# A change to a kernel

A Trainium2 kernel in raw Bass. Each change is traced through the code before it is run; then its result is given, and at the end why.

## The inputs

From the reference program:

~~~python
D_MODEL = 1024
BATCH = 1
SEQ = 512
DEPTH = 2
HEAD_DIM = 64
MLA_HEADS = 6
MLA_NOPE = 64
MLA_ROPE = 32
MLA_V = 64
MLA_Q_LORA = 256
MLA_KV_LORA = 128
NSA_HEADS = 6
NSA_KV_HEADS = 2
NSA_GROUP = NSA_HEADS // NSA_KV_HEADS
NSA_BRANCHES = 3
CMP_LEN = 32
CMP_STRIDE = 16
CMP_HIDDEN = 128
SEL_LEN = 64
SEL_TOPK = 16
WINDOW = 512
SB_HEADS = 4
D_MIX = MLA_HEADS * MLA_V + NSA_HEADS * HEAD_DIM + SB_HEADS * HEAD_DIM
D_FF = 2816
ROPE_THETA = 500000.0
PARTIAL_ROT = HEAD_DIM // 4
Q_BLOCK = 128
EPS = 1e-6
NEG_INF = -1e30
FORCE_SCORE = 1e4
NSA_KV_W = NSA_KV_HEADS * HEAD_DIM
IN_WIDTHS = (MLA_Q_LORA, MLA_KV_LORA, MLA_ROPE,
             NSA_HEADS * HEAD_DIM,
             NSA_KV_W, NSA_KV_W, NSA_KV_W, NSA_KV_W, NSA_KV_W, NSA_KV_W,
             NSA_HEADS * NSA_BRANCHES,
             SB_HEADS * HEAD_DIM, SB_HEADS * HEAD_DIM, SB_HEADS * HEAD_DIM)
D_IN = sum(IN_WIDTHS)
DEPTH_2 = 1
CHUNK = 128
GM_GROUPS = 8
GM_GROUP_DIM = 64
WINDOW_2 = 128
Q_HEADS = 8
def setup_inputs(seed=0):
    out = dict(first_inputs(seed))
    for name, value in second_inputs(seed + 1).items():
        if name != "x":
            out[name + "_2"] = value
    return out
def setup_inputs(seed=0):
    import zlib
    import numpy as np
    out = dict(_drawn_inputs(seed))
    spreads = {}
    factors = {'mla_q_norm': 5.514,
     'mla_kv_norm': 4.479,
     'nsa_gate_bias': 4.326,
     'nsa_cmp_pos_k': 8.0,
     'ffn2_norm': 2.926,
     'attn_norm_g_2': 3.288,
     'gm_v_norm_g_2': 6.896,
     'gm_b_spatial_2': 6.128,
     'attn_sinks_2': 61.112,
     'ffn_norm_g_2': 2.679,
     'router_group_b_2': 3.308,
     'router_expert_b_2': 32.913}
    for name, (base, spread) in spreads.items():
        noise = np.random.default_rng([zlib.crc32(name.encode()), seed]).standard_normal(out[name].shape)
        drawn = base * np.exp(spread * noise) if base else spread * noise
        out[name] = __import__('jax').numpy.asarray(drawn.astype(out[name].dtype))
    for name, factor in factors.items():
        out[name] = (out[name] * factor).astype(out[name].dtype)
    return out
~~~

## The kernel

This version passes the check below. Parts that the changes do not touch are left out, as marked.

~~~python
from contextlib import ExitStack
import numpy as np
import concourse.bass as bass
from concourse import mybir
ALU = mybir.AluOpType
ACT = mybir.ActivationFunctionType
AX = mybir.AxisListType
F32 = mybir.dt.float32
F32R = mybir.dt.float32r
P = 128
S = 512
D = 1024
KC = D // P
# ... lines 14 to 16 left out
DEPTH = 2
D_FF = 2816
FS = 256
# ... lines 20 to 129 left out
P_LOAD, Q_LOAD = (14, 15, 16, 18), 17
# ... lines 131 to 147 left out
XF = 512
# ... lines 149 to 157 left out
def build(nc, a, out):
    with ExitStack() as ctx:
        def sb(name, shape):
            return ctx.enter_context(nc.sbuf_tensor(name, shape, F32))
        def sem(name):
            return ctx.enter_context(nc.semaphore(name))
        const = sb("const", [P, _CN])
        def cst(name, rows=P, lo=0, hi=None):
            c0, c1 = _CONST[name]
            return const[0:rows, c0 + lo:(c1 if hi is None else c0 + hi)]
        ident = cst("ident")
        x_T = sb("x_T", [P, KC, S])
        place_of = {"h_T": nc.sbuf_base}
        h_T = sb("h_T", [P, KC, S])
        place_of["o_T"] = nc.sbuf_base
        o_T = sb("o_T", [P, KC, S])
        place_of["weights"] = nc.sbuf_base
        slot = [sb(f"weights{s}", [P, 2048]) for s in range(3)]
        place_of["hid"] = nc.sbuf_base
        hid = sb("hid", [P, 4, S])
        place_of["exp_tile"] = nc.sbuf_base
        et = sb("exp_tile", [P, 2, S])
        rt = sb("recip_tile", [P, S])
        place_of["lora"] = nc.sbuf_base
        lora = sb("lora", [P, 4, S])
        place_of["rstd"] = nc.sbuf_base
        rstd = sb("rstd", [P, S])
        place_of["arena"] = nc.sbuf_base
        arena = sb("arena", [P, 18000])
        place_of["probs"] = nc.sbuf_base
        probs = sb("probs", [P, 3, S])
# ... lines 189 to 217 left out
        eps = sb("eps", [P, 1])
        rstd_T = sb("rstd_T", [P, TB])
        eps_sq = sb("eps_sq", [P, 1])
        g_both = sb("g_both", [P, 2, KC])
        slot_ids = ctx.enter_context(nc.sbuf_tensor("slot_ids", [P, NX, 2], mybir.dt.int32))
        off = [0]
        def view(*dims):
            n = int(np.prod(dims))
            v = arena[:, off[0]:off[0] + n]
            off[0] += n
            if len(dims) == 2:
                v = v.rearrange("p (a b) -> p a b", b=dims[1])
            return v
# ... lines 231 to 238 left out
        sk_T = view(2, S)
        sv = view(TB, 256)
        pairs, pos_at, cmp_in = [], [], []
        for _ in range(2):
            first = off[0]
            pairs.append(view(2, S))
# ... lines 245 to 252 stand in the diff
        v2 = view(TB, P)
        sig_a_at = off[0]
        sig_a = view(KC, S)
        sig_b = arena[:, 0:KC * S].rearrange("p (a b) -> p a b", b=S)
        bias_t = view(8, 256)
# ... lines 258 to 268 stand in the diff
        xhid = probs[:, 0, :]
        sig = rt[:, :]
        logit_T = rt[0:20, :]
        y_slot = [probs_T, et]
        x_rows = h_tok
        y_got = arena[:, 0:8 * D].rearrange("p (j d) -> p j d", d=D)
        g_fin = arena[:, 16384:16384 + D]
        def split_at(name, shape, region, first=0):
            return nc.alloc_sbuf_tensor_at(name, shape, F32R, offset=place_of[region] + 4 * first)
        sums = probs_T[:, 0, :]
        gated = [probs[:, c, :] for c in range(2)]
        gated2 = [probs[:, 2, :], rt[:, :]]
        mix_sq = [arena[:, 10240 + S * c:10240 + S * (c + 1)] for c in range(4)]
        mix_sq += [arena[:, 14336 + S * c:14336 + S * (c + 1)] for c in range(4)]
        ffn_sq = [h_T[:, c, :] for c in range(KC)]
        route_sq = [probs[:, c, :] for c in range(3)] + [probs_T[:, c, :] for c in range(2)]
        route_sq += [et[:, c, :] for c in range(2)] + [arena[:, 17408:17920]]
        h_hi = split_at("h_hi", [P, KC, S], "arena")
        h_lo = split_at("h_lo", [P, KC, S], "arena", 4096)
# ... lines 288 to 293 left out
        mix_h = [split_at("mix_h_hi", [P, KC, S], "o_T"), split_at("mix_h_lo", [P, KC, S], "h_T")]
# ... lines 295 to 299 left out
        x_lo = {"g": [split_at(f"xg_lo{j}", [P, XG], "arena", 4096 * j) for j in range(2)],
                "u": [split_at(f"xu_lo{j}", [P, XG], "arena", 8192 + 4096 * j) for j in range(2)],
                "d": [split_at(f"xd_lo{j}", [P, XG], "weights", 4096 * j) for j in range(2)]}
        x_hi = {"g": [split_at(f"xg_hi{j}", [P, XG], "arena", 4096 * j + XG) for j in range(2)],
                "u": [split_at(f"xu_hi{j}", [P, XG], "arena", 8192 + 4096 * j + XG) for j in range(2)],
                "d": [split_at("xd_hi0", [P, XG], "weights", XG), split_at("xd_hi1", [P, XG], "hid")]}
        mine_hi = [split_at(f"mine_hi{q}", [P, KC, P], "h_T", 2 * D * q) for q in range(2)]
# ... lines 307 to 313 stand in the diff
        ab_hi2 = split_at("ab_hi2", [P, 4, S], "h_T")
        ab_hi = [ab_hi0[:, c, :] for c in range(3)] + [ab_hi1[:, :]] + [ab_hi2[:, c, :] for c in range(4)]
        ab_lo = split_at("ab_lo", [P, KC, S], "arena", ab_at)
        merged_hi = split_at("merged_hi", [P, KC, S], "o_T")
        merged_lo = split_at("merged_lo", [P, KC, S], "arena", sig_a_at)
        o_hi = split_at("o_hi", [P, KC, S], "h_T")
# ... lines 320 to 322 left out
        LOAD_COLS = [KC * w for w in (256, 224, 256, 256, 256, 256, 128, 256, 256, 256)]
        acc = [ctx.enter_context(nc.psum_tensor(f"acc{i}", [P, S], F32)) for i in range(2)]
        score = [ctx.enter_context(nc.psum_tensor(f"score{i}", [P, S], F32)) for i in range(4)]
        turn = [ctx.enter_context(nc.psum_tensor(f"turn{i}", [P, S], F32)) for i in range(2)]
# ... lines 327 to 343 left out
        acc_full = sem("acc_full")
        acc_free = [sem(f"acc_free{i}") for i in range(2)]
        x_final = sem("x_final")
        squared = sem("squared")
        summed = sem("summed")
        ssq_full = sem("ssq_full")
        rstd_ready = sem("rstd_ready")
        h_ready = sem("h_ready")
# ... lines 352 to 357 left out
        h_hi_ready = sem("h_hi_ready")
        h_split = sem("h_split")
# ... lines 360 to 400 left out
        ws_loaded = sem("ws_loaded")
# ... lines 402 to 406 left out
        sec_hi_ready = sem("sec_hi_ready")
        sec_split = sem("sec_split")
# ... lines 409 to 460 left out
        def full_at(l, base, n):
            return at(l, TLF, base + n + 1)
# ... lines 463 to 486 left out
        def s3(s, c, n):
            return slot[s][:, 0:c * n].rearrange("p (c n) -> p c n", n=n)
        SECOND = ([("u", 0), ("u", 256), ("v", 0), ("v", 256), ("q", 0), ("q", 256), ("kv", 0)]
                  + [("gate", c) for c in range(0, 2048, 256)]
                  + [("pa", 0), ("pa", 512), ("pb", 0), ("pb", 512)]
# ... lines 492 to 499 stand in the diff
                 + [("sv", c, None) for c in range(4)]
                 + [("gate", c, 7 + c // 2) for c in range(6, 16)]
                 + [("pa", c, 15 + c // 4) for c in range(8)]
                 + [("pb", c, 17 + c // 4) for c in range(8)]
# ... lines 504 to 507 left out
        T2 = {(n, i): j for j, (n, i, _) in enumerate(SEC_T)}
        LAST2 = {ld: j for j, (_, _, ld) in enumerate(SEC_T) if ld is not None}
# ... lines 510 to 512 left out
        def _(sp):
# ... lines 514 to 516 left out
            def params():
                sp.dma_start(const[:, 256:_CN], a["const"][:, 256:_CN]).then_inc(const_loaded, 16)
                with nc.allow_non_contiguous_dma(reason="small parameter vectors, once"):
# ... lines 520 to 535 left out
                    sp.dma_start(gbias[:, :, :],
                                 a["nsa_gate_bias"].partition_broadcast(P)).then_inc(params_loaded, 16)
# ... lines 538 to 565 left out
            def mix_loads(l):
                wi = w_in[l]
                def cols(s, c0, n, at_=0, w=256):
                    sp.dma_start(s3(s, KC, w)[:, :, at_:at_ + n], wi[:, :, c0:c0 + n]).then_inc(w_loaded[s], 16)
                for n in range(NLM):
# ... lines 571 to 623 left out
                    else:
                        sp.dma_start(s3(s, 2, D), w_out[l][:, 6:8, :]).then_inc(w_loaded[s], 16)
            for l in range(DEPTH):
                ffn(l, 0)
                mix_loads(l)
                ffn(l, 1)
            L = DEPTH
            sp.wait_ge(x_final, KC * (3 * DEPTH + 1))
            sp.dma_start(ws_n, a["gm_w_spatial_2"][0].rearrange("g t s -> t g s")).then_inc(ws_loaded, 16)
            sp.dma_start(gv, a["gm_v_norm_g_2"][0].partition_broadcast(P)).then_inc(ws_loaded, 16)
            for n, (name, c0) in enumerate(SECOND):
                s = n % 3
                if n < 3:
                    sp.wait_ge(w_split[s], slices_at(L, 0, 0))
                else:
                    sp.wait_ge(acc_full, full_at(L, 0, LAST2[n - 3] + 1))
                if name == "q":
                    for c in range(2):
                        for g in range(2):
# ... lines 643 to 654 left out
            sp.wait_ge(acc_full, full_at(L, 0, T2["wo", KC - 1] + 1))
            sp.dma_start(g_fin, a["final_norm_g_2"].partition_broadcast(P)).then_inc(gfin_loaded, 16)
# ... lines 657 to 699 left out
        L = DEPTH
# ... lines 701 to 745 left out
        def swa_info(n):
            h, i = SWA_UNITS[n]
            g, c = h // 4, h % 4
            lo = max(0, i - 1)
# ... lines 750 to 759 left out
        def _(pe):
# ... lines 761 to 777 left out
            def slices(l, ph):
                base, gub = (B1, B2)[ph], ph * 2 * NSL
                def half(sl, w):
# ... lines 781 to 786 left out
                    hi, lo = [t[:, :].rearrange("p (c n) -> p c n", n=FS) for t in (w_hi[w], w_lo[w])]
                    def chunk(c, kc):
                        cols = slice(c * P, (c + 1) * P)
# ... lines 790 to 809 left out
                def down(sl, par, last):
# ... lines 811 to 813 left out
                    hi, lo = [t[:, :].rearrange("p (c n) -> p c n", n=D) for t in (w_hi[tile], w_lo[tile])]
                    for c in range(KC):
                        pe.wait_ge(acc_free[c % 2], at(l, TL // 2, base // 2 + sl * (KC // 2) + c // 2 + 1))
                        cols = slice(c * P, (c + 1) * P)
# ... lines 818 to 894 left out
            def mix(l):
# ... lines 896 to 1020 left out
                def out_first(c):
# ... lines 1022 to 1027 left out
                    for kc in range(6):
                        cols = slice(kc * 256 + (c % 2) * P, kc * 256 + (c % 2) * P + P)
                        hi, lo = out_hi[j % 2][:, cols], out_lo[P_LOAD[j] % 3][:, cols]
# ... lines 1031 to 1064 left out
            pe.sem_inc(acc_free[0], 1)
            pe.sem_inc(acc_free[1], 1)
            pe.sem_inc(acc_full, 1)
# ... lines 1068 to 1075 left out
            for c in range(KC):
                if c % 2 == 0:
                    pe.wait_ge(x_loaded[c // 2], 16)
                if c >= 2:
                    pe.wait_ge(x_final, c - 1)
                for b in range(TB):
                    m = nc.tensor.transpose(turn[c % 2][:, b * P:(b + 1) * P], x_in[:, b, c * P:(c + 1) * P], ident)
                m.then_inc(xt_full, 1)
            for l in range(DEPTH):
                slices(l, 0)
                if l == 0:
# ... lines 1087 to 1102 stand in the diff
                    if j >= 2:
                        pe.wait_ge(htok_ready, j - 1)
                    for c in range(4):
                        m = nc.tensor.transpose(turn[j % 2][:, c * P:(c + 1) * P],
# ... lines 1107 to 1113 stand in the diff
            def chunk_of(ps, ld, width, col, hi, lo, kcs, n_k, ready=None, sem_=h_split):
                for kc in kcs:
                    if ready is not None:
                        pe.wait_ge(sem_, ready + kc + 1)
                    m = three_parts(ps, ld, slice(kc * width + col, kc * width + col + P), hi(kc), lo(kc),
                                    kc == 0, kc == n_k - 1)
                return m
            def tokens_of(ps, ld, col, n, blocks):
                for j, b in enumerate(blocks):
                    cols = slice(b * P, (b + 1) * P)
                    for kc in range(KC):
                        m = three_parts(ps[:, j * n:(j + 1) * n], ld, slice(kc * 256 + col, kc * 256 + col + n),
                                        mix_h[0][:, kc, cols], mix_h[1][:, kc, cols], kc == 0, kc == KC - 1, tokens=True)
                return m
            def normed(t):
                return lambda kc: t[:, kc, :]
# ... lines 1130 to 1136 stand in the diff
                n = T2["sv", i]
                ps = acc_wait(L, 0, n)
                if i == 0:
                    pe.wait_ge(vn_ready, 1)
                mm(ps[:, :].rearrange("p (b t) -> p b t", t=P), cst("group_rows", 8, i * P, (i + 1) * P),
# ... lines 1142 to 1147 left out
                m.then_inc(acc_full, 1)
# ... lines 1149 to 1195 left out
            for n, (name, i, ld) in enumerate(SEC_T):
                if name == "sv":
                    continue
                if name == "gate":
                    if i == 0:
                        sliding_and_gates()
# ... lines 1202 to 1208 stand in the diff
                    pe.wait_ge(rstd_ready, 3 * L + 3)
                    for b in range(TB):
                        m = nc.tensor.transpose(turn[1][:, b * P:(b + 1) * P], rstd[:, b * P:(b + 1) * P], ident)
                    m.then_inc(rstd_turned, 1)
# ... lines 1213 to 1219 left out
                if ld is not None:
                    pe.wait_ge(sec_split, ld + 1)
# ... lines 1222 to 1237 left out
                elif name == "route":
                    for kc in range(KC):
                        if kc == 2:
                            pe.wait_ge(summed, 3 * L + 3)
                            mm(turn[0][:, :], cst("ones"), route_sq[0], start=True, stop=False)
                            pe.wait_ge(squared, (3 * L + 2) * KC + KC)
                            mm(turn[0][:, :], cst("ones"), route_sq[KC - 1], start=False, stop=True).then_inc(ssq_full, 1)
                        pe.wait_ge(h_ready, KC * 2 + kc + 1)
# ... lines 1246 to 1269 left out
            def gate_or_up(t, bank, n, q):
                for j in range(2):
                    pe.wait_ge(x_lo_ready[t], n * 2 + j + 1)
                    hi, lo = (w[t][j][:, :].rearrange("p (c f) -> p c f", f=XF) for w in (x_hi, x_lo))
# ... lines 1274 to 1284 left out
            def down_x(n, extra=None):
                pe.wait_ge(xhid_split, n + 1)
                pe.wait_ge(yslot_ready, n + 1)
                for j in range(2):
# ... lines 1289 to 1293 left out
                    hi, lo = (w[t][j][:, :].rearrange("p (c d) -> p c d", d=D) for w in (x_hi, x_lo))
                    for c in range(2):
                        for hf in range(2):
                            cols = slice(hf * S, (hf + 1) * S)
# ... lines 1298 to 1345 left out
        def _(act):
            fn = nc.scalar.activation
            def split_weights(l, ph, w, sl, tile=None):
# ... lines 1349 to 1351 left out
                fn(w_hi[tile][:, :], slot[w][:, :], ACT.Copy).then_inc(w_hi_ready[w], 1)
            def split_mix(l, n):
                dmas = NSL + sum(MIX_DMAS[n % 3:n + 1:3])
                act.wait_ge(w_loaded[n % 3], at(l, 16 * SLOT_DMAS[n % 3], 16 * dmas))
                if n >= 2:
                    act.wait_ge(acc_full, mix_full(l, LAST_TICKET[n - 2] + 1))
                w = LOAD_COLS[n]
                fn(mix_w[n % 2][0][:, 0:w], slot[n % 3][:, 0:w], ACT.Copy).then_inc(mix_w_hi_ready, 1)
            def split_second(n):
                s = n % 3
# ... lines 1362 to 1387 stand in the diff
                act.drain()
                fn(rstd[:, :], rstd[:, :], ACT.Exp, scale=-0.5).then_inc(rstd_ready, 1)
            def enter(k, sq, hi, first_gate=None):
                for c in range(KC):
                    if first_gate is not None and c == first_gate[2]:
                        split_weights(*first_gate[0:2], 0, 0)
                    act.wait_ge(x_final, k * KC + c + 1)
                    fn(hi[:, c, :], x_T[:, c, :], ACT.Copy, scale=gains[:, bass.ds(k, 1), c:c + 1][:, 0, :]
                       ).then_inc(h_hi_ready, 1)
                    fn(sq[c], x_T[:, c, :], ACT.Square).then_inc(squared, 1)
            def norm(k):
                for c in range(KC):
                    act.wait_ge(x_final, k * KC + c + 1)
                    fn(h_T[:, c, :], x_T[:, c, :], ACT.Square).then_inc(squared, 1)
                row_scale(k)
            def slices(l, ph):
                gub, fb = ph * 2 * NSL, (F1, F2)[ph]
                def step(sl):
# ... lines 1406 to 1410 left out
                    if later:
                        if not isinstance(sl, int) or sl >= 2:
                            act.wait_ge(acc_full, full_at(l, fb, (sl - 1) * KC))
# ... lines 1414 to 1418 left out
                    for c in range(2):
                        fn(et[:, c, :], gated[c], ACT.Tanh, scale=0.5).then_inc(sig_ready, 1)
# ... lines 1421 to 1426 left out
            def attend(l, per, u0, n_units, info, fr, fbase, head0, dest, sink):
                def exps(n):
# ... lines 1429 to 1436 left out
                    if sink:
                        m = fn(stats[:, 3, st:st + 1], sinks[:, u["h"]:u["h"] + 1], ACT.Exp,
                               bias=stats[:, 0, st:st + 1])
# ... lines 1440 to 1466 left out
            def mix(l):
                split_mix(l, 1)
                row_scale(l * 3 + 1)
                for n, (name, i, ld, who) in enumerate(MIX):
                    if who == "act":
# ... lines 1472 to 1477 left out
                        elif name in ("vsw", "sv"):
                            t, _ = EVAC[name, i]
                            for j in range(2):
                                cols = slice(j * 256, (j + 1) * 256)
# ... lines 1482 to 1579 left out
            def sliding_and_gates():
                u0 = L * NU
                def exps(n):
# ... lines 1583 to 1587 left out
                    fn(stats[:, 3, st:st + 1], sinks[:, u["h"]:u["h"] + 1], ACT.Exp,
                       bias=stats[:, 0, st:st + 1]).then_inc(exp_ready, 1)
# ... lines 1590 to 1602 left out
                def gate_out(g):
                    n = T2["gate", g]
                    act.wait_ge(acc_full, full_at(L, 0, n + 1))
# ... lines 1606 to 1608 left out
                    fn((sig_a if g < 8 else sig_b)[:, g % 8, :], acc[n % 2][:, :], ACT.Tanh, scale=0.5
                       ).then_inc(acc_free[n % 2], 1)
# ... lines 1611 to 1614 left out
                for n in range(NSW):
# ... lines 1616 to 1620 left out
                    if n == SV_STEP:
                        for c in range(4):
                            act.wait_ge(ab_ready, 4)
                            fn(ab_hi[c], ab_T[:, c, :], ACT.Copy).then_inc(ab_hi_ready, 1)
# ... lines 1625 to 1628 left out
                for c in range(4, 8):
                    fn(ab_hi[c], ab_T[:, c, :], ACT.Copy).then_inc(ab_hi_ready, 1)
            TANH_AT = {("u", 1): (0,), ("u", 2): (1,), ("u", 3): (2,), ("v", 0): (3,), ("v", 3): (4,), ("q", 0): (5,),
                       ("q", 1): (6,), ("q", 2): (7,)}
# ... lines 1633 to 1644 stand in the diff
                    elif name == "q":
                        m = fn(q2[:, i, :], ps, ACT.Copy, scale=HD ** -0.5)
                    elif name == "k":
                        m = fn(k2, ps, ACT.Copy)
                    elif name == "vtok":
                        m = fn(v2.rearrange("p a b -> p (a b)"), ps, ACT.Copy)
                    m.then_inc(acc_free[n % 2], 1)
# ... lines 1652 to 1655 left out
                if name == "k":
# ... lines 1657 to 1659 left out
                    fn(lnst[:, 3, :], lnst[:, 2, :], ACT.Exp, scale=-0.5).then_inc(ln_rstd, 1)
                if name == "pb":
                    act.wait_ge(merged_ready, i + 1)
                    fn(merged_hi[:, i, :], sig_a[:, i, :], ACT.Copy).then_inc(merged_hi_ready, 1)
                if name == "route":
                    k = 3 * L + 2
                    for c in range(KC):
                        act.wait_ge(x_final, k * KC + c + 1)
                        fn(route_sq[c], x_T[:, c, :], ACT.Square).then_inc(squared, 1)
                        fn(h_T[:, c, :], x_T[:, c, :], ACT.Copy, scale=gains[:, k, c:c + 1]).then_inc(h_ready, 1)
# ... lines 1670 to 1674 left out
                    for j in range(2 * TB):
                        act.wait_ge(htok_full, j + 1)
                        fn(h_tok[:, j // 2, (j % 2) * S:(j % 2 + 1) * S], turn[j % 2][:, :], ACT.Copy,
                           scale=rstd_T[:, j // 2:j // 2 + 1]).then_inc(htok_ready, 1)
# ... lines 1679 to 1747 left out
            for n in range(2 * TB):
                act.wait_ge(x_turned, n + 1)
                fn(x_rows[:, n // 2, (n % 2) * S:(n % 2 + 1) * S], turn[n % 2][:, :], ACT.Copy).then_inc(xtok_ready, 1)
            for b in range(TB):
                act.wait_ge(fin_pre, b + 1)
                fn(y_got[:, 2 * b + 1, :], y_got[:, 2 * b, :], ACT.Square, accum_out=fin[:, 0, b:b + 1])
                if b % 2 == 1:
# ... lines 1755 to 1758 left out
                    fn(fin[:, 2, two], fin[:, 1, two], ACT.Exp, scale=-0.5).then_inc(fin_rstd, 1)
        @block.vector
        def _(dve):
            V = nc.vector
            def split_weights(l, ph, w, sl, tile=None, half=None):
                tile = w if tile is None else tile
                cols = slice(0, 2048) if half is None else slice(1024 * half, 1024 * half + 1024)
# ... lines 1766 to 1769 left out
            def split_mix(l, n, half=None):
                dve.wait_ge(mix_w_hi_ready, at(l, N_SPLIT, n + 1))
                cols = slice(0, LOAD_COLS[n]) if half is None else slice(1024 * half, 1024 * half + 1024)
                m = V.tensor_tensor(mix_w[n % 2][1][:, cols], slot[n % 3][:, cols], mix_w[n % 2][0][:, cols],
                                    ALU.subtract)
                if half != 0:
                    m.then_inc(mix_w_split, 1)
            def low(l, nth, c):
                hi, lo = mix_h if nth == 1 else (h_hi, h_lo)
# ... lines 1779 to 1784 stand in the diff
                for c in range(2, n):
                    dve.drain()
                    m = V.tensor_tensor(out, out, sq[c], ALU.add)
                m.then_inc(summed, 1)
            def window_row():
# ... lines 1790 to 1792 left out
                V.tensor_tensor(rrow, turn[1][0:8, 0:384], cst("window_row", rows=8), ALU.add).then_inc(relrow_ready, 1)
# ... lines 1794 to 1797 left out
            def slices(l, ph):
                base, gub = (F1, F2)[ph], ph * 2 * NSL
                def gate(sl):
                    if isinstance(sl, int) and sl == 0:
                        dve.wait_ge(rstd_ready, l * 3 + 2 * ph + 1)
# ... lines 1803 to 1813 left out
                def hidden(sl, par, parts=range(3)):
                    for part in parts:
# ... lines 1816 to 1822 left out
                        else:
                            V.tensor_tensor(hid_lo[:, 2 * par:2 * par + 2, :], et[:, :, :],
                                            hid_hi[:, 2 * par:2 * par + 2, :], ALU.subtract).then_inc(hid_done, 2)
                entering = (l, 1) if ph == 0 else (l + 1, 0) if l + 1 < DEPTH else None
                def down(sl, last=False, chunks=range(KC)):
                    for c in chunks:
                        dve.wait_ge(acc_full, full_at(l, base, sl * KC + c + 1))
                        V.scalar_tensor_tensor(x_T[:, c, :], acc[c % 2][:, :], 0.25, x_T[:, c, :],
# ... lines 1831 to 1838 stand in the diff
                        down(sl - 2)
                    hidden(sl - 1, 1 - par)
                    split_weights(l, ph, 1, sl)
                    split_weights(l, ph, 2, sl - 1)
                    gate(sl)
# ... lines 1844 to 1850 left out
                def between(c):
                    down(NSL - 2, chunks=(c,))
                    if c < 2:
                        if ph == 1:
                            split_weights(l, ph, 2, NSL - 1, tile=ph, half=c)
                    elif c < 5:
                        hidden(NSL - 1, 0, (c - 2,))
                    elif c < 7 and ph == 0:
# ... lines 1859 to 1864 stand in the diff
                    between(c)
                down(NSL - 1, True)
            def attend(l, per, u0, n_units, info, sink):
                def maxima(n):
# ... lines 1869 to 2114 left out
            V.memset(eps[:, :], EPS).then_inc(eps_ready, 1)
            for c in range(KC):
                dve.wait_ge(xt_full, c + 1)
                V.tensor_copy(x_T[:, c, :], turn[c % 2][:, :]).then_inc(x_final, 1)
                dve.drain()
            for l in range(DEPTH):
# ... lines 2121 to 2124 left out
                            split_weights(l, 0, 0, 0)
                else:
                    low(l, 0, KC - 1)
                add_squares(l * 3, ffn_sq, KC - 1)
# ... lines 2129 to 2166 stand in the diff
                    dve.drain().then_inc(x_final, 1)
            norm_both()
            gx = [u_T[:, c, :] for c in range(4)] + [vtok[:, b, :] for b in range(TB)]
            def gelu_in(j):
                x, t = gx[j], gelu_t[j % 2][:, :]
# ... lines 2172 to 2197 left out
            def scale_v():
                dve.wait_ge(ln_rstd, 1)
                dve.wait_ge(ws_loaded, 32)
# ... lines 2201 to 2267 left out
            for n, (name, i, ld) in enumerate(SEC_T):
# ... lines 2269 to 2273 left out
                if name in ("pa", "pb", "wo", "routet"):
                    dve.wait_ge(acc_full, full_at(L, 0, n + 1))
                if name == "pa":
                    V.scalar_tensor_tensor(sig_a[:, i, :], sig_a[:, i, :], 1.0, ps[:, :], ALU.add, ALU.mult
                                           ).then_inc(acc_free[n % 2], 1)
                elif name == "pb":
                    dve.drain()
                    V.scalar_tensor_tensor(gv, sig_b[:, i, :], 1.0, ps[:, :], ALU.add, ALU.mult
                                           ).then_inc(acc_free[n % 2], 1)
                    dve.drain()
                    V.tensor_tensor(sig_a[:, i, :], sig_a[:, i, :], gv, ALU.add).then_inc(merged_ready, 1)
                    if i >= 1:
                        merged_low(i - 1)
                for j in IN_AT.get((name, i), ()):
                    gelu_at(j)
                for j in OUT_AT.get((name, i), ()):
# ... lines 2290 to 2297 stand in the diff
                    V.scalar_tensor_tensor(x_T[:, i, :], ps[:, :], 0.5, x_T[:, i, :], ALU.mult, ALU.add
                                           ).then_inc(acc_free[n % 2], 1)
                    dve.drain().then_inc(x_final, 1)
                    if i >= 2:
                        dve.wait_ge(squared, (3 * L + 2) * KC + i)
                        m = V.tensor_tensor(route_sq[0], route_sq[0], route_sq[i - 1], ALU.add)
                        if i == KC - 1:
                            m.then_inc(summed, 1)
                elif name == "route":
                    dve.wait_ge(rstd_ready, 3 * L + 3)
                    dve.wait_ge(acc_full, full_at(L, 0, n + 1))
                    V.tensor_tensor(logit_T, ps[0:20, :], rstd[0:20, :], ALU.mult).then_inc(acc_free[n % 2], 1)
# ... lines 2310 to 2312 left out
                elif name == "rank":
# ... lines 2314 to 2325 left out
                    dve.wait_ge(acc_full, full_at(L, 0, n + 1))
# ... lines 2327 to 2329 left out
                    m.then_inc(acc_free[n % 2], 1)
# ... lines 2331 to 2483 left out
~~~

## The check

Each version is built for the chip and then run in the instruction-level simulator with its race detector on. The run must end, and the outputs must be finite and agree with the reference within bounds. A version can fail by a data race, a semaphore race, a deadlock, NaN or inf, wrong values, a read of memory that it has not written, or a refusal by the build. The simulator fills memory that was never written with NaN and refuses most reads of bytes that still belong to an earlier tile.

## Change 1, to the kernel above

~~~diff
--- before.py
+++ after.py
@@ -245,8 +245,7 @@
             pos_at.append(view(16, 2)[:, :, 0])
             cmp_in.append(first)
         assert cmp_in[1] + 2 * S + 31 + 16 * 30 < 18000
-        off[0] = 0
-        u_T = view(4, S)
+        off[0] = 2048
         vtok = view(TB, S)
         q2 = view(4, S)
         k2 = view(S)
@@ -258,11 +257,12 @@
         gv = view(S)
         ab_at = off[0]
         ab_T = view(8, S)
+        u_T = ab_T[:, 0:4, :]
         assert off[0] <= 18000, off[0]
         ws_T = et[:, :, :].rearrange("p a (b c) -> p (a b) c", c=P)
         ws_n = probs_T[:, :, :].rearrange("p a (b c) -> p (a b) c", c=P)
         rrow = rx[0:8, :, :, :].rearrange("p a b c -> p (a b c)")[:, 0:384]
-        gelu_t = [rt, rstd]
+        gelu_t = [probs[:, c, :] for c in range(2)]
         h_tok = o_T[:, :, :].rearrange("p a b -> p (a b)").rearrange("p (b d) -> p b d", d=D)
         slot_in = [lora[:, 2 * q:2 * q + 2, :].rearrange("p a b -> p (a b)") for q in range(2)]
         onehot = lora[:, 0:2, :].rearrange("p a b -> p (a b)").rearrange("p (j r) -> p j r", r=P)
@@ -307,7 +307,10 @@
         mine_lo = [split_at(f"mine_lo{q}", [P, KC, P], "h_T", 2 * D * q + D) for q in range(2)]
         xhid_hi = split_at("xhid_hi", [P, 4, P], "probs", S)
         xhid_lo = split_at("xhid_lo", [P, 4, P], "probs", 2 * S)
-        sec_hi = [split_at("sec_hi0", [P, 2048], "hid"), split_at("sec_hi1", [P, 2048], "lora")]
+        sec_ring = [split_at("sec_hi0", [P, 2048], "hid"), split_at("sec_hi1", [P, 2048], "lora")]
+        sec_first = split_at("sec_first", [P, 2048], "arena", 8192)
+        def sec_hi(n):
+            return sec_first if n == 0 else sec_ring[n % 2]
         sec_lo = [split_at(f"sec_lo{s}", [P, 2048], "weights", 2048 * s) for s in range(3)]
         ab_hi0 = split_at("ab_hi0", [P, 3, S], "exp_tile")
         ab_hi1 = split_at("ab_hi1", [P, S], "rstd")
@@ -492,8 +495,8 @@
                   + [("wo", c) for c in range(0, 1024, 256)])
         SEC_DMAS = [4 if n == "q" else 1 for n, _ in SECOND]
         NSEC = len(SECOND)
-        SEC_T = ([("wst", b, None) for b in range(2)]
-                 + [("u", c, c // 2) for c in range(4)]
+        SEC_T = ([("u", c, c // 2) for c in range(4)]
+                 + [("wst", b, None) for b in range(2)]
                  + [("v", b, 2 + b // 2) for b in range(4)]
                  + [("q", c, 4 + c // 2) for c in range(4)] + [("k", 0, 6), ("vtok", 0, 6)]
                  + [("gate", c, 7 + c // 2) for c in range(6)]
@@ -1087,16 +1090,6 @@
                     window_bias()
                 mix(l)
                 slices(l, 1)
-            for c in range(4):
-                pe.wait_ge(squared, 3 * L * KC + c + 1)
-                mm(turn[1][:, :], cst("ones"), o_T[:, c, :], start=c == 0, stop=False)
-            for c in range(5, KC):
-                pe.wait_ge(squared, 3 * L * KC + c + 1)
-                mm(turn[0][:, :], cst("ones"), h_T[:, c, :], start=c == 5, stop=False)
-            pe.wait_ge(summed, 3 * L + 1)
-            mm(turn[0][:, :], cst("ones"), gated2[0], start=False, stop=True)
-            pe.wait_ge(summed, 3 * L + 2)
-            mm(turn[1][:, :], cst("ones"), o_T[:, 4, :], start=False, stop=True).then_inc(ssq_full, 2)
             def turn_h(j0, j1):
                 for j in range(j0, j1):
                     b, hf = j // 2, j % 2
@@ -1107,7 +1100,7 @@
                                                 h_T[:, 4 * hf + c, b * P:(b + 1) * P], ident)
                     m.then_inc(htok_full, 1)
             def three_parts(ps, ld, w_sl, hi, lo, first, last, tokens=False):
-                for j, (w, h) in enumerate(((sec_hi[ld % 2], hi), (sec_hi[ld % 2], lo), (sec_lo[ld % 3], hi))):
+                for j, (w, h) in enumerate(((sec_hi(ld), hi), (sec_hi(ld), lo), (sec_lo[ld % 3], hi))):
                     m = mm(ps, *((h, w[:, w_sl]) if tokens else (w[:, w_sl], h)), start=first and j == 0,
                            stop=last and j == 2)
                 return m
@@ -1130,7 +1123,8 @@
             def linear2(n, name, i, ld, kcs=range(KC), ready=None):
                 ps = acc_wait(L, 0, n) if kcs[0] == 0 else acc[n % 2]
                 pe.wait_ge(sec_split, ld + 1)
-                m = chunk_of(ps[:, :], ld, 256, (i % 2) * P, normed(mix_h[0]), normed(mix_h[1]), kcs, KC, ready)
+                hi, lo = (h_hi, h_lo) if name == "u" else mix_h
+                m = chunk_of(ps[:, :], ld, 256, (i % 2) * P, normed(hi), normed(lo), kcs, KC, ready)
                 if kcs[-1] == KC - 1:
                     m.then_inc(acc_full, 1)
             def spatial(i):
@@ -1202,7 +1196,17 @@
                     continue
                 if name in ("u", "q", "k"):
                     linear2(n, name, i, ld, ready=3 * KC * L if (name, i) == ("u", 0) else None)
+                    if (name, i) == ("u", 0):
+                        pe.wait_ge(summed, 3 * L + 1)
+                        mm(turn[1][:, :], cst("ones"), o_T[:, 0, :], start=True, stop=False)
+                        pe.wait_ge(squared, (3 * L + 2) * KC)
+                        mm(turn[1][:, :], cst("ones"), o_T[:, KC - 1, :], start=False, stop=True).then_inc(ssq_full, 1)
+                    if (name, i) == ("u", 1):
+                        pe.wait_ge(summed, 3 * L + 2)
+                        mm(turn[0][:, :], cst("ones"), gated2[0], start=True, stop=True).then_inc(ssq_full, 1)
                     continue
+                if (name, i) == ("v", 0):
+                    pe.wait_ge(h_split, 3 * KC * L + 2 * KC)
                 if (name, i) == ("wst", 0):
                     pe.wait_ge(ws_loaded, 32)
                 if name == "routet":
@@ -1362,26 +1366,26 @@
                 act.wait_ge(w_loaded[s], 16 * (L * SLOT_DMAS[s] + sum(SEC_DMAS[s:n + 1:3])))
                 if n >= 2:
                     act.wait_ge(acc_full, full_at(L, 0, LAST2[n - 2] + 1))
-                fn(sec_hi[n % 2][:, :], slot[s][:, :], ACT.Copy).then_inc(sec_hi_ready, 1)
+                fn(sec_hi(n)[:, :], slot[s][:, :], ACT.Copy).then_inc(sec_hi_ready, 1)
             def norm_both():
                 k = 3 * L
+                split_second(0)
                 for c in range(KC):
                     act.wait_ge(x_final, k * KC + c + 1)
-                    fn(h_T[:, c, :], x_T[:, c, :], ACT.Square)
-                    act.drain()
-                    fn(o_T[:, c, :], h_T[:, c, :], ACT.Copy, scale=g_both[:, 0, c:c + 1]
-                       ).then_inc(squared, 1 if c < KC - 1 else KC + 1)
-                split_second(0)
-                act.wait_ge(ssq_full, k + 2)
-                fn(rstd[:, :], turn[0][:, :], ACT.Ln, scale=1.0 / D, bias=eps[:, :])
+                    fn(h_hi[:, c, :], x_T[:, c, :], ACT.Copy, scale=g_both[:, 1, c:c + 1]).then_inc(h_hi_ready, 1)
+                    fn(h_T[:, c, :], x_T[:, c, :], ACT.Square).then_inc(squared, 1)
+                act.drain()
+                for c in range(KC):
+                    fn(o_T[:, c, :], h_T[:, c, :], ACT.Copy, scale=g_both[:, 0, c:c + 1]).then_inc(squared, 1)
+                split_second(1)
+                act.wait_ge(ssq_full, k + 1)
                 fn(rt[:, :], turn[1][:, :], ACT.Ln, scale=1.0 / D, bias=eps_sq[:, :])
                 act.drain()
-                fn(rstd[:, :], rstd[:, :], ACT.Exp, scale=-0.5)
-                fn(rt[:, :], rt[:, :], ACT.Exp, scale=-0.5).then_inc(rstd_ready, 2)
+                fn(rt[:, :], rt[:, :], ACT.Exp, scale=-0.5).then_inc(rstd_ready, 1)
                 for c in range(KC):
                     act.wait_ge(h_ready, c + 1)
                     fn(mix_h[0][:, c, :], h_T[:, c, :], ACT.Copy).then_inc(h_hi_ready, 1)
-                split_second(1)
+                row_scale(k + 1)
             def row_scale(k):
                 act.wait_ge(ssq_full, k + 1)
                 fn(rstd[:, :], turn[0][:, :], ACT.Ln, scale=1.0 / D, bias=eps[:, :])
@@ -1633,12 +1637,10 @@
             for n, (name, i, ld) in enumerate(SEC_T):
                 if (name, i) == ("gate", 0):
                     sliding_and_gates()
-                if name in ("u", "v", "q", "k", "vtok"):
+                if name in ("v", "q", "k", "vtok"):
                     act.wait_ge(acc_full, full_at(L, 0, n + 1))
                     ps = acc[n % 2][:, :]
-                    if name == "u":
-                        m = fn(u_T[:, i, :], ps, ACT.Copy, scale=0.5)
-                    elif name == "v":
+                    if name == "v":
                         b, hf = i % 2, i // 2
                         m = fn(vtok[:, 2 * b:2 * b + 2, hf * 256:(hf + 1) * 256],
                                ps.rearrange("p (a b) -> p a b", b=256), ACT.Copy, scale=0.5)
@@ -1779,6 +1781,16 @@
                 dve.wait_ge(h_hi_ready, at(l, 3 * KC, nth * KC + c + 1))
                 V.scalar_tensor_tensor(lo[:, c, :], x_T[:, c, :], gains[:, bass.ds(l * 3 + nth, 1), c:c + 1][:, 0, :],
                                        hi[:, c, :], ALU.mult, ALU.subtract).then_inc(h_split, 1)
+            def split_second(n, half=None):
+                dve.wait_ge(sec_hi_ready, n + 1)
+                cols = slice(0, 2048) if half is None else slice(1024 * half, 1024 * half + 1024)
+                m = V.tensor_tensor(sec_lo[n % 3][:, cols], slot[n % 3][:, cols], sec_hi(n)[:, cols], ALU.subtract)
+                if half != 0:
+                    m.then_inc(sec_split, 1)
+            def low_both(c):
+                dve.wait_ge(h_hi_ready, 3 * KC * L + c + 1)
+                V.scalar_tensor_tensor(h_lo[:, c, :], x_T[:, c, :], g_both[:, 1, c:c + 1], h_hi[:, c, :],
+                                       ALU.mult, ALU.subtract).then_inc(h_split, 1)
             def add_squares(k, sq, n, out=sums):
                 dve.wait_ge(squared, k * KC + n)
                 m = V.tensor_tensor(out, sq[0], sq[1], ALU.add)
@@ -1831,8 +1843,8 @@
                                                ALU.mult, ALU.add).then_inc(acc_free[c % 2], 1)
                         if last:
                             dve.drain().then_inc(x_final, 1)
-                            if entering is not None and c >= 1:
-                                low(*entering, c - 1)
+                            if c >= 1:
+                                low(*entering, c - 1) if entering is not None else low_both(c - 1)
                 def step(sl, par):
                     split_weights(l, ph, 0, sl)
                     if not isinstance(sl, int) or sl >= 2:
@@ -1859,6 +1871,8 @@
                         split_mix(l, 0, half=c - 5)
                     elif c < 7 and l + 1 < DEPTH:
                         split_weights(l + 1, 0, 0, 0, half=c - 5)
+                    elif c < 7:
+                        split_second(0, half=c - 5)
                 if ph == 0:
                     split_weights(l, ph, 2, NSL - 1, tile=ph)
                 for c in range(KC):
@@ -2129,38 +2143,47 @@
                 slices(l, 0)
                 mix(l)
                 slices(l, 1)
-            def split_second(n):
-                dve.wait_ge(sec_hi_ready, n + 1)
-                V.tensor_tensor(sec_lo[n % 3][:, :], slot[n % 3][:, :], sec_hi[n % 2][:, :], ALU.subtract
-                                ).then_inc(sec_split, 1)
             def turned_weights(i):
                 n = T2["wst", i]
                 dve.wait_ge(acc_full, full_at(L, 0, n + 1))
                 V.tensor_tensor(ws_T[:, 4 * i:4 * i + 4, :], acc[n % 2][:, :].rearrange("p (g t) -> p g t", t=P),
                                 cst("tril").unsqueeze(1).broadcast_to([P, 4, P]), ALU.mult
                                 ).then_inc(acc_free[n % 2], 1)
+            def evac_u(i):
+                n = T2["u", i]
+                dve.wait_ge(acc_full, full_at(L, 0, n + 1))
+                V.scalar_tensor_tensor(u_T[:, i, :], acc[n % 2][:, :], 0.5, rt[:, :], ALU.mult, ALU.mult
+                                       ).then_inc(acc_free[n % 2], 1)
             def norm_both():
+                def scaled(chunks):
+                    for c in chunks:
+                        V.scalar_tensor_tensor(h_T[:, c, :], x_T[:, c, :], g_both[:, 1, c:c + 1],
+                                               rt[:, :], ALU.mult, ALU.mult).then_inc(h_ready, 1)
+                        if c >= 1:
+                            low(c - 1)
                 def low(c):
                     dve.drain()
-                    dve.wait_ge(h_hi_ready, 3 * KC * L + c + 1)
+                    dve.wait_ge(h_hi_ready, 3 * KC * L + KC + c + 1)
                     V.tensor_tensor(mix_h[1][:, c, :], h_T[:, c, :], mix_h[0][:, c, :], ALU.subtract).then_inc(h_split, 1)
-                add_squares(3 * L, ffn_sq, 5, gated2[0])
-                dve.wait_ge(squared, 3 * L * KC + KC)
-                for c in range(5, KC):
+                low_both(KC - 1)
+                for c in range(1, KC - 1):
+                    dve.wait_ge(squared, (3 * L + 1) * KC + c + 1)
+                    m = V.tensor_tensor(o_T[:, 0, :], o_T[:, 0, :], o_T[:, c, :], ALU.add)
                     dve.drain()
-                    m = V.tensor_tensor(o_T[:, 4, :], o_T[:, 4, :], o_T[:, c, :], ALU.add)
                 m.then_inc(summed, 1)
-                split_second(0)
-                for i in range(2):
-                    turned_weights(i)
+                add_squares(3 * L, ffn_sq, KC, gated2[0])
+                dve.wait_ge(rstd_ready, 3 * L + 1)
+                evac_u(0)
+                split_second(1)
+                scaled(range(4))
+                evac_u(1)
+                scaled(range(4, KC))
+                low(KC - 1)
+                evac_u(2)
+                split_second(2)
+                evac_u(3)
+            def scale_x():
                 dve.wait_ge(rstd_ready, 3 * L + 2)
-                for c in range(KC):
-                    V.scalar_tensor_tensor(h_T[:, c, :], x_T[:, c, :], g_both[:, 1, c:c + 1],
-                                           rt[:, :], ALU.mult, ALU.mult).then_inc(h_ready, 1)
-                    if c >= 1:
-                        low(c - 1)
-                low(KC - 1)
-                split_second(1)
                 for c in range(KC):
                     V.scalar_tensor_tensor(x_T[:, c, :], x_T[:, c, :], gains[:, 3 * L, c:c + 1],
                                            rstd[:, :], ALU.mult, ALU.mult).then_inc(h_ready, 1)
@@ -2290,8 +2313,12 @@
                     gelu_out(j)
                 if (name, i) == ("q", 2):
                     center()
-                if ld is not None and name != "gate" and LAST2[ld] == n and ld + 2 < NSEC:
+                if name == "wst":
+                    turned_weights(i)
+                if ld is not None and name != "gate" and LAST2[ld] == n and 2 < ld + 2 < NSEC:
                     split_second(ld + 2)
+                if (name, i) == ("v", 2):
+                    scale_x()
                 if (name, i) == ("pb", 7):
                     merged_low(7)
                 if name == "wo":
~~~

### Trace

1. The hunks in order.
 - Views: `off[0] = 2048` replaces the `u_T` view at arena 0. `u_T` becomes `ab_T[:, 0:4, :]`. `gelu_t` moves from rt and rstd to probs columns 0 and 1.
 - `sec_hi` becomes a function: n = 0 uses `sec_first` (arena 8192), other n use the ring in hid and lora.
 - `SEC_T`: the four u tickets go before the two wst tickets.
 - PE: the block of ones matmuls into turn[0] and turn[1] is removed, `three_parts` calls `sec_hi(ld)`, and `linear2` uses h_hi and h_lo for u. Smaller ones matmuls follow u0 and u1, and v0 gains a wait on h_split.
 - ACT `norm_both`: `split_second(0)` comes first, then h_hi, squares, gained squares, `split_second(1)`, the Ln/Exp part on rt, the mix_h[0] copies and `row_scale(k + 1)`. The u evacuation leaves ACT.
 - DVE: `split_second` with a half argument and `low_both` are defined earlier. The last `down` calls `low_both`. `between` gains `split_second(0, half=c - 5)`. `evac_u`, a new `norm_both` and `scale_x` are added, and the loop calls `turned_weights`, `split_second` and `scale_x` at new places.

2. Arena offsets, in fp32 columns. vtok is 2048..4096, q2 4096..6144, k2 6144..6656, v2 6656..7168, sig_a 7168..11264, bias_t 11264..13312, gv 13312..13824 and ab_T 13824..17920, which is within 18000. Nothing after u_T moves, because the removed view had 4 × 512 = 2048 columns. `u_T` is now 13824..15872. h_hi takes 0..4096, h_lo 4096..8192 and sec_first 8192..10240, so these three are disjoint from each other and from u_T. Space is unaffected, since `split_at` places tensors over existing regions.

3. Could v's evacuation into vtok, 2048..4096, overwrite h_hi while u still reads it? The ACT branch waits `acc_full` for the v ticket, which follows all u tickets on PE. The Trainium skill's TensorE page says matmuls start and complete in program order, so the u reads are finished. That closes it.

4. The new early work on DVE comes next. In `between(c)` the branches run as follows for l = 1, ph = 1. For c = 0 and 1 the third weights are split. For c = 2, 3, 4 `hidden` is called. For c = 5 the test `c < 7 and ph == 0` is false, and `c < 7 and l + 1 < DEPTH` is 2 < 2, also false. So `elif c < 7: split_second(0, half=c - 5)` runs with half 0, and for c = 6 with half 1. Its first line is `dve.wait_ge(sec_hi_ready, n + 1)`, so DVE stops at c = 5 until sec_hi_ready reaches 1.

5. Who makes sec_hi_ready reach 1? The increment printed is in ACT's `split_second`: `fn(sec_hi(n)[:, :], slot[s][:, :], ACT.Copy).then_inc(sec_hi_ready, 1)`. For n = 0 it first executes `act.wait_ge(w_loaded[s], 16 * (L * SLOT_DMAS[s] + sum(SEC_DMAS[s:n + 1:3])))`. With s = 0 and n = 0 the slice is `SEC_DMAS[0:1:3]`, one entry, for the name u, worth 1. So w_loaded[0] must be 16 above everything that the two layers load into slot 0. `if n >= 2` is false, so no accumulator wait stands there. Moving this call to the head of ACT's `norm_both` removes ACT's own x_final waits from in front of it.

6. Who loads slot 0 for SECOND[0]? SP, after both layers, runs: `L = DEPTH`, `sp.wait_ge(x_final, KC * (3 * DEPTH + 1))`, then the two ws_loaded DMAs (ws_n and gv), then `for n, (name, c0) in enumerate(SECOND)`. For n = 0 it also waits `w_split[s]` for the last layer's split. The x_final wait is for 8 × 7 = 56. The diff has no hunk between the `SEC_T` list and the PE code, so this SP order stands.

7. What is x_final when DVE reaches c = 5? The transposed input gives KC = 8 (`V.tensor_copy(...).then_inc(x_final, 1)`). Each layer has three entries to the next normalisation, 8 each, so 8 + 48 = 56 after both layers. The index in ACT's `norm_both`, `k * KC + c + 1` with k = 3L = 6, gives 49..56 for the eight chunks finished by the last FFN. Those eight increments are the `dve.drain().then_inc(x_final, 1)` under `if last:`, executed by `down(NSL - 1, True)`.

8. Question: could those increments precede the wait? The tail of `slices` reads: `for c in range(KC):` `between(c)`, and after that loop `down(NSL - 1, True)`. Inside `between`, `down(NSL - 2, chunks=(c,))` leaves last at False, so it raises acc_free only. At c = 5 in layer 1, ph = 1, x_final is therefore 48. DVE's queue is in order, and a wait on it holds everything behind it.

9. The ring is then closed. DVE at `between(5)` waits sec_hi_ready >= 1. ACT waits w_loaded[0] for the SECOND[0] transfer. SP waits x_final >= 56 before issuing that transfer. x_final stays at 48 until DVE executes `down(NSL - 1, True)`, which sits behind DVE's own wait.

10. Could another producer break the ring? The earlier halves for layer 0, `split_weights(l + 1, 0, 0, 0, half=c - 5)`, concern weights that SP loads inside its per-layer loop, before the x_final wait, so that path does not stall in the same way. In the old code `split_second(0)` was in DVE's `norm_both`, after `slices(l, 1)`, hence after 56. Left-out lines could help by loading SECOND[0] elsewhere, but the SECOND loop starts at n = 0 with no entry skipped and waits for n < 3 as well, so the 16 comes from there.

11. The remaining places, briefly. The DVE sum of o_T chunks 1..6 into o_T[:, 0] is followed by the PE matmuls on chunks 0 and 7, which cover all eight. rstd_ready gets 1 from the rt part and 1 from `row_scale(k + 1)`, matching 3L + 1 and 3L + 2. `scale_x` runs at v2 after the h_ready increments of `scaled`. `split_second` at ld = 0 is excluded by `2 < ld + 2`, because n = 2 is split in `norm_both`. gelu_t in probs depends partly on left-out lines. None of these is reached before the stop.

12. Weighing. The ring in step 9 needs no particular timing; every schedule reaches it, before any of the second program's matmuls. No earlier fault was found: the changed writes before that point are only definitions, and `sec_first` has not been touched. The forecast is that the run stops with DVE, ACT and SP waiting on one another, at the end of the last layer's second FFN.

Verdict before the run: it deadlocks (chance of passing: 3 in 100).

### Result

The version deadlocked.

~~~text
DeadlockException: Deadlock detected!
simulate(): machine quiescent with 57 timeline(s) still parked — deadlock:
  core 0 I-11337: parked on SemWait { wait: SyncWait { sync_type: semaphore, id: 108, ant_name: Some("w_loaded0"), wait_mode: sem_ge_imm, wait_value: Some(1008), wait_reg: None }, receive_overhead_ns: 8 }
  core 0 I-15836: parked on SemWait { wait: SyncWait { sync_type: semaphore, id: 180, ant_name: Some("sec_hi_ready"), wait_mode: sem_ge_imm, wait_value: Some(1), wait_reg: None }, receive_overhead_ns: 7 }
[cut]
~~~

## Trying a fix

Steps 6, 8 and 9 already found it: I-11337 is ACT's wait for w_loaded0 >= 1008 and I-15836 DVE's for sec_hi_ready >= 1. SP's wait is among the cut lines. SECOND[0] must be issued before x_final reaches 56, which keeps the early split; its slot needs only w_split[0].

~~~diff
--- before.py
+++ after.py
@@ -632,9 +632,10 @@
                 ffn(l, 1)
             L = DEPTH
-            sp.wait_ge(x_final, KC * (3 * DEPTH + 1))
-            sp.dma_start(ws_n, a["gm_w_spatial_2"][0].rearrange("g t s -> t g s")).then_inc(ws_loaded, 16)
-            sp.dma_start(gv, a["gm_v_norm_g_2"][0].partition_broadcast(P)).then_inc(ws_loaded, 16)
             for n, (name, c0) in enumerate(SECOND):
                 s = n % 3
+                if n == 1:
+                    sp.wait_ge(x_final, KC * (3 * DEPTH + 1))
+                    sp.dma_start(ws_n, a["gm_w_spatial_2"][0].rearrange("g t s -> t g s")).then_inc(ws_loaded, 16)
+                    sp.dma_start(gv, a["gm_v_norm_g_2"][0].partition_broadcast(P)).then_inc(ws_loaded, 16)
                 if n < 3:
                     sp.wait_ge(w_split[s], slices_at(L, 0, 0))
~~~

SP now needs only w_split[0] for SECOND[0], and DVE makes the last split of slot 0 before between(5). ACT then raises sec_hi_ready and DVE reaches the last down. ws_n, gv and the later slots keep the x_final wait, and no DMA count changes. The main risk is a second fault hidden so far: sec_first at arena 8192 may overlap a weight tile that PE still reads, and the new places of u_T and gelu_t rest partly on left-out lines. Chance of passing: 72 in 100.

The patched version passed the check.

The pass confirms that the ring is gone and that the feared second fault does not show in the simulator; the patched version was not run on a chip. The patch cures the fault, gives up no part of the change and adds no order: the loads n = 1 and 2, `ws_n` and `gv` keep the x_final wait that they had. That `w_split[0]` alone frees the slot rested partly on left-out lines. Moving DVE's two halves of `split_second(0)` back behind `down(NSL - 1, True)`, and ACT's `split_second(0)` behind its h_hi copies, would also break the ring, but it would take back the early split.

## Why change 1 failed

Each queue stops at an unmet wait, so a wait may not depend on anything queued behind it; the rule comes from the code. Before the change, DVE's `split_second(0)` stood in its `norm_both`, behind all the increments that SP's wait counts. A chip would hang too, by the same lines; the Trainium skill's page on debugging hangs lists unsatisfiable semaphore waits as a cause. No chip run is shown.

The trace in hindsight. The forecast was right, by the real cause. Steps 4 to 9 decided it, and they hold: they follow DVE's early wait through ACT to SP. The printed message shows the DVE and ACT waits parked; SP's wait is not in the printed part, and the pass of the patched version, which moves only that wait and the two ws_loaded DMAs behind it, bears it out.

Step 11 rested on left-out lines for gelu_t; the patched version settles that doubt for the simulator only.

To carry over. When a split or wait is moved earlier on one engine, follow its producer back through every queue, the load's issuing queue included, and check that no wait there needs, directly or through other queues, something queued behind the moved wait.
